# A change to a kernel

A Trainium2 kernel in raw Bass. Each change is traced through the code before it is run; then its result is given, and at the end why.

## The inputs

From the reference program:

~~~python
D_MODEL = 1024
BATCH = 1
SEQ = 512
DEPTH = 2
GRID_W = 64
CTX_LEN = 256
Q_BLOCK = 128
ROPE_THETA = 10000.0
EPS = 1e-6
GQA_HEADS = 6
GQA_KV_HEADS = 2
GQA_HEAD_DIM = 64
GQA_WIDTH = GQA_HEADS * GQA_HEAD_DIM
DIFF_HEADS = 4
DIFF_QK_DIM = 32
DIFF_V_DIM = 64
DIFF_WIDTH = DIFF_HEADS * DIFF_V_DIM
MLA_HEADS = 6
MLA_NOPE = 64
MLA_ROPE = 32
MLA_V = 64
MLA_Q_RANK = 192
MLA_KV_RANK = 128
MLA_WIDTH = MLA_HEADS * MLA_V
MIX_WIDTH = GQA_WIDTH + DIFF_WIDTH + MLA_WIDTH
IN_SIZES = (
    GQA_HEADS * GQA_HEAD_DIM,
    GQA_KV_HEADS * GQA_HEAD_DIM,
    GQA_KV_HEADS * GQA_HEAD_DIM,
    2 * DIFF_HEADS * DIFF_QK_DIM,
    2 * DIFF_HEADS * DIFF_QK_DIM,
    DIFF_HEADS * DIFF_V_DIM,
    MLA_Q_RANK,
    MLA_KV_RANK,
    MLA_ROPE,
    GQA_WIDTH,
    DIFF_WIDTH,
    MLA_WIDTH,
)
IN_COLS = int(sum(IN_SIZES))
IN_SPLITS = tuple(int(s) for s in np.cumsum(IN_SIZES)[:-1])
DEEPNORM_ALPHA = (2.0 * DEPTH) ** 0.25
DEEPNORM_BETA = (8.0 * DEPTH) ** -0.25
def setup_inputs(seed: int = 0) -> dict:
    key = jax.random.key(seed)
    ks = jax.random.split(key, 21)
    def nrm(k, shape, s):
        return jax.random.normal(k, shape, jnp.float32) * s
    def gain(k, shape):
        return 1.0 + 0.02 * jax.random.normal(k, shape, jnp.float32)
    return {
        "x": nrm(ks[0], (BATCH, SEQ, D_MODEL), 1.0),
        "c": nrm(ks[1], (BATCH, D_MODEL), 1.0),
        "ctx": nrm(ks[2], (BATCH, CTX_LEN, D_MODEL), 1.0),
        "c_ctx": nrm(ks[3], (D_MODEL,), 1.0),
        "w_ada": nrm(ks[4], (DEPTH, D_MODEL, 3 * D_MODEL), 0.5 * D_MODEL ** -0.5),
        "b_ada": nrm(ks[5], (DEPTH, 3 * D_MODEL), 0.02),
        "w_in": nrm(ks[6], (DEPTH, D_MODEL, IN_COLS), D_MODEL ** -0.5),
        "gqa_q_g": gain(ks[7], (DEPTH, GQA_HEAD_DIM)),
        "gqa_k_g": gain(ks[8], (DEPTH, GQA_HEAD_DIM)),
        "diff_lq1": nrm(ks[9], (DEPTH, DIFF_QK_DIM), 0.1),
        "diff_lk1": nrm(ks[10], (DEPTH, DIFF_QK_DIM), 0.1),
        "diff_lq2": nrm(ks[11], (DEPTH, DIFF_QK_DIM), 0.1),
        "diff_lk2": nrm(ks[12], (DEPTH, DIFF_QK_DIM), 0.1),
        "diff_subln_g": gain(ks[13], (DEPTH, DIFF_V_DIM)),
        "mla_q_g": gain(ks[14], (DEPTH, MLA_Q_RANK)),
        "w_uq": nrm(ks[15], (DEPTH, MLA_Q_RANK, MLA_HEADS * (MLA_NOPE + MLA_ROPE)), MLA_Q_RANK ** -0.5),
        "mla_kv_g": gain(ks[16], (DEPTH, MLA_KV_RANK)),
        "w_ukv": nrm(ks[17], (DEPTH, MLA_KV_RANK, MLA_HEADS * (MLA_NOPE + MLA_V)), MLA_KV_RANK ** -0.5),
        "w_out": nrm(ks[18], (DEPTH, MIX_WIDTH, D_MODEL), DEEPNORM_BETA * MIX_WIDTH ** -0.5),
        "ln_g": gain(ks[19], (DEPTH, D_MODEL)),
        "ln_b": nrm(ks[20], (DEPTH, D_MODEL), 0.02),
    }
def setup_inputs(seed=0):
    import zlib
    import numpy as np
    out = dict(_drawn_inputs(seed))
    spreads = {}
    factors = {'ctx': 6.198,
     'c_ctx': 3.474,
     'b_ada': 8.0,
     'gqa_q_g': 8.0,
     'gqa_k_g': 8.0,
     'diff_lq1': 8.0,
     'diff_lk1': 8.0,
     'diff_lq2': 8.0,
     'diff_lk2': 8.0,
     'diff_subln_g': 8.0,
     'mla_q_g': 8.0,
     'w_uq': 8.0,
     'mla_kv_g': 8.0,
     'w_ukv': 4.22}
    for name, (base, spread) in spreads.items():
        noise = np.random.default_rng([zlib.crc32(name.encode()), seed]).standard_normal(out[name].shape)
        drawn = base * np.exp(spread * noise) if base else spread * noise
        out[name] = __import__('jax').numpy.asarray(drawn.astype(out[name].dtype))
    for name, factor in factors.items():
        out[name] = (out[name] * factor).astype(out[name].dtype)
    return out
~~~

## The kernel

This version passes the check below. Parts that the changes do not touch are left out, as marked.

~~~python
import math
from contextlib import ExitStack
import numpy as np
import concourse.bass as bass
from concourse import mybir
F32 = mybir.dt.float32
F32R = mybir.dt.float32r
ACT = mybir.ActivationFunctionType
ALU = mybir.AluOpType
AX = mybir.AxisListType
P = 128
D = 1024
KD = D // P
DEPTH = 2
NCTX, NLAT = 256, 512
NTOK = NCTX + NLAT
TILES = NTOK // P
CT = NCTX // P
# ... lines 19 to 21 left out
GROUPS = [list(range(CT)), list(range(CT, TILES))]
# ... lines 23 to 31 left out
CHUNK_ORDER = [0, 1, 2, 4, 3, 5]
RANK_Q, RANK_KV = 192, 128
UQ = 96
NUNIT = 20
NSLOT = 4
# ... lines 37 to 56 left out
def count(keys):
    return {k: n + 1 for n, k in enumerate(keys)}
# ... lines 59 to 62 left out
    return [("tc", L, j, g) for j in range(4) for g in range(2)
            if not (L == DEPTH - 1 and g == 0 and j < 2)]
def layer_uses(L):
# ... lines 66 to 73 stand in the diff
            before += transposed_blocks(L, 0)
        if c == 4:
            before += transposed_blocks(L, 4)
# ... lines 77 to 83 stand in the diff
for _L in range(DEPTH):
    _b, _a = layer_uses(_L)
    USES += _b
# ... lines 87 to 98 stand in the diff
    PIECES += [("ukv", _L, 0, 0)] + [("uq", _L, j, 0) for j in range(2)]
    SLICES += [("ukv", _L, 0, 0)] + [("uq", _L, j, 0) for j in range(2)]
    PIECES += [("out", _L, h, kp) for h in range(2) for kp in range(KD // 2)]
    SLICES += [("out", _L, h, k) for h in range(2) for k in range(KD)]
PIECE = {k: n for n, k in enumerate(PIECES)}
NRAW = 3
N_SLICE = count(SLICES)
RING_SLICES = [s for s in SLICES if s[0] == "in" or (s[0] == "out" and s[2] == 0)]
RING_AT = {s: n for n, s in enumerate(RING_SLICES)}
N_USED = count([s for s in RING_SLICES if s[3] < KD - 1])
NW = 3
def piece_of(s):
# ... lines 111 to 121 stand in the diff
    ROOTS += [("gqa", _L, t) for t in range(TILES)]
    ROOTS += [("mla", _L, t) for t in range(TILES)]
    ROOTS += [("diff", _L, u) for u in range(7, 14, 2)]
# ... lines 125 to 133 left out
for _L in range(DEPTH):
    for _i in STEPS:
# ... lines 136 to 156 left out
STACKED = {}
for _n, (_L, _u) in enumerate(UNITS):
    STACKED[_n] = STACKED.get(_n - NSLOT, 0) + 16 * DMAS[family(_u)]
# ... lines 160 to 165 stand in the diff
        def sem(name):
            return stack.enter_context(nc.semaphore(name))
        area_a = sb("area_a", [P, 2 * KD * NTOK], F32R)
        area_b = sb("area_b", [P, KD * NTOK])
        area_g = sb("area_g", [P, TILES, D])
# ... lines 171 to 173 left out
        w_raw = sb("w_raw", [P, NRAW, 2, 512])
        ukv = sb("ukv", [P, 2, 768], F32R)
        area_z = sb("area_z", [P, TILES, 512])
        parts = sb("parts", [P, 4, NTOK], F32R)
# ... lines 178 to 184 stand in the diff
        gains = sb("gains", [P, DEPTH, 2, 64])
        mgain = sb("mgain", [P, DEPTH, RANK_Q + RANK_KV])
        sgain = sb("sgain", [P, DEPTH, 64])
# ... lines 188 to 198 stand in the diff
        rstd = sb("rstd", [P, 48])
        half = sb("half", [P, 48])
        negmax = sb("negmax", [P, 2, TILES])
        m_row = sb("m_row", [TILES, 2, P], F32R)
        rec = sb("rec", [P, TILES])
        banks = stack.enter_context(nc.psum_tensor("banks", [P, 8, 512], F32))
        h_t = area_a[:].rearrange("p (s k n) -> p s k n", s=2, k=KD)
        slots = area_a[:].rearrange("p (s f n) -> p s f n", s=NSLOT, f=4)
        xb = area_b[:].rearrange("p (t d) -> p t d", t=TILES)
# ... lines 208 to 225 stand in the diff
        stored = sem("stored")
        pool_const = sem("pool_const")
        dve_const = sem("dve_const")
        w_hi = sem("w_hi")
        w_lo = sem("w_lo")
        w_used = sem("w_used")
        ada_used = sem("ada_used")
        filled = sem("filled")
        free_act = sem("free_act")
        free_dve = sem("free_dve")
        var_ready = sem("var_ready")
        root_ready = sem("root_ready")
        xn_ready = sem("xn_ready")
        h_ready = sem("h_ready")
# ... lines 240 to 261 left out
        lam_exp = sem("lam_exp")
        x_new = sem("x_new")
        scaled = sem("scaled")
# ... lines 265 to 272 stand in the diff
        N_XN = count([(L, t) for L in range(DEPTH) for t in range(TILES)])
        N_NEW = count([(L, t) for L in range(DEPTH) for t in q_tiles(L)])
        NX = [TILES * 16, TILES * 32, TILES * 32 + len(GROUPS[1]) * 16]
        DOTS = 2
        def stacked(eng, n):
# ... lines 278 to 284 stand in the diff
                    eng.wait_ge(free_dve, N_FREE_DVE[k])
                else:
                    eng.wait_ge(free_act, N_FREE_ACT[k])
        def tokens(g):
            return slice(GROUPS[g][0] * P, (GROUPS[g][-1] + 1) * P)
# ... lines 290 to 297 left out
        def _(sp):
            def x_rows(L, t):
                if L:
                    return x_mid[t * P:(t + 1) * P, :]
                return ctx_in[0, t * P:(t + 1) * P, :] if t < CT else x[0, (t - CT) * P:(t - CT + 1) * P, :]
            def load_piece(p):
# ... lines 304 to 326 stand in the diff
                        sp.dma_start(slot[:, :, at:at + w], src).then_inc(done, 16)
                        at += w
                elif kind == "uq":
                    sp.dma_start(slot[0:UQ].rearrange("p a n -> p (a n)")[:, 0:576],
                                 w_uq[L, a * UQ:(a + 1) * UQ, :]).then_inc(done, 16)
                elif kind == "ukv":
                    sp.dma_start(slot.rearrange("p a n -> p (a n)")[:, 0:768], w_ukv[L]).then_inc(done, 16)
# ... lines 334 to 343 stand in the diff
                sp.dma_start(rt[64:128, :], rope_t).then_inc(consts_in, 16)
                for L in range(DEPTH):
                    sp.dma_start(gains[:, L, 0, :], gqa_q_g[L].partition_broadcast(P)).then_inc(consts_in, 16)
                    sp.dma_start(gains[:, L, 1, :], gqa_k_g[L].partition_broadcast(P)).then_inc(consts_in, 16)
                    sp.dma_start(mgain[:, L, 0:RANK_Q], mla_q_g[L].partition_broadcast(P)).then_inc(consts_in, 16)
                    sp.dma_start(mgain[:, L, RANK_Q:], mla_kv_g[L].partition_broadcast(P)).then_inc(consts_in, 16)
                    sp.dma_start(sgain[:, L, :], subln_g[L].partition_broadcast(P)).then_inc(consts_in, 16)
                    for i in range(4):
                        sp.dma_start(lam_in[:, L, i, :], lam_vec[i][L].partition_broadcast(P)).then_inc(consts_in, 16)
            def move(dst, src):
                return sp.dma_start(dst.bitcast(F32), src.bitcast(F32))
            def load_unit(L, u):
                n = UN[L, u]
                s = slots[:, n % NSLOT]
                done = stack_in[n % NSLOT]
# ... lines 359 to 361 left out
                if family(u) == "gqa":
# ... lines 363 to 366 left out
                    rows = [(0, 0, 64, 0, r, q), (0, 64, 128, 1, r, q), (1, 0, 64, 0, r, q),
# ... lines 368 to 371 left out
                elif family(u) == "diff":
                    r = k = 32 * ((u - 6) % 4)
                    sp.wait_ge(split_lo, N_SPLIT[L, 6 if u < 10 else 10])
                    rows = [(0, 0, 32, 0, r, q), (0, 32, 64, 1, r, q), (0, 64, 96, 0, r, q),
# ... lines 376 to 379 left out
                else:
                    sp.wait_ge(free_dve, N_FREE_DVE[compressed_blocks(L)[-1]])
                    rows = []
# ... lines 383 to 386 left out
                for f, r0, r1, part, src, cols in rows:
                    move(s[r0:r1, f, cols], parts[src:src + w, part, cols]).then_inc(done, 16)
                if n == 0:
                    sp.wait_ge(dve_const, 1)
                move(one.rearrange("o (t n) -> o t n", n=P), across(ones_r[:], TILES)).then_inc(done, 16)
            def load_maxrow(L, u):
                n = UN[L, u]
                sp.wait_ge(mrow_ready, n + 1)
                nt = len(q_tiles(L))
                f = 1 if family(u) == "gqa" else 0
                row = ROW[family(u)]
# ... lines 398 to 411 stand in the diff
                        load_unit(L, i + 3)
                    if 0 <= i + 1 < NUNIT:
# ... lines 414 to 417 left out
                gs = range(2) if L < DEPTH - 1 else [1]
                sp.wait_ge(filled, USE["hT", L, list(gs)[0], 0] + 1)
                if L:
                    sp.wait_ge(stored, 16 * TILES)
# ... lines 422 to 427 stand in the diff
                    load_piece(p)
                if L < DEPTH - 1:
                    for p in [p for p in PIECES if p[1] == L + 1][:NRAW]:
# ... lines 431 to 436 stand in the diff
                q = RING_SLICES[n]
                if q in N_USED:
                    eng.wait_ge(w_used, N_USED[q])
                elif q[0] == "in":
                    eng.wait_ge(filled, USE["z", q[1], q[2], TILES - 1] + 1)
                else:
                    eng.wait_ge(filled, USE["y", q[1], 0, TILES - 1] + 1)
        def late_slice(k):
            area, at = (cmp_t, k) if k < 6 else (parts, k - 6)
            flat = area[:].rearrange("p a n -> p (a n)")
            return [flat[:, (2 * at + i) * 512:(2 * at + i + 1) * 512] for i in range(2)]
        def w_views(s):
            kind, L, a, k = s
            raw = w_raw[:, PIECE[piece_of(s)] % NRAW]
            if kind == "out" and a == 1:
                hi, lo = late_slice(k)
                return [(raw[:, k % 2, :], hi, lo)]
            if kind in ("in", "out"):
                w = WIDTH[a] if kind == "in" else 512
                slot = RING_AT[s] % NW
# ... lines 457 to 479 left out
        MAXROWS = {"gqa": 128, "diff": 96, "mla": 96}
# ... lines 481 to 484 left out
        NP = 3
        @block.tensor
        def _(pe):
            def three(dst, a, b, first=True, last=True):
# ... lines 489 to 524 stand in the diff
                    s = ("in", L, c_, k)
                    slot = RING_AT[s] % NW
                    pe.wait_ge(w_lo, N_SLICE[s])
                    for t in tiles:
                        use = ("z", L, c_, t)
# ... lines 530 to 536 stand in the diff
                        if k == KD - 1:
# ... lines 538 to 543 stand in the diff
                    freed(pe, use)
                    for i, t in enumerate(GROUPS[g]):
                        if (L, first // 2, t) in N_Z:
                            pe.wait_ge(z_ready, N_Z[L, first // 2, t])
                        else:
                            pe.wait_ge(free_act, N_FREE_ACT["z", L, first // 2, t])
                        mm = nc.tensor.transpose(bank(use)[:, i * P:(i + 1) * P],
                                                 area_z[:, t, (b - first) * P:(b - first + 1) * P], ident[:])
                    mm.then_inc(filled, 1)
            def turn_compressed(L):
                at = [(0, 96), (96, 192), (192, 320), (256, 352)]
                for use in compressed_blocks(L):
# ... lines 556 to 558 left out
                    for i, t in enumerate(GROUPS[g]):
                        pe.wait_ge(z_ready, N_Z[L, 3, t])
                        mm = nc.tensor.transpose(bank(use)[0:b - a, i * P:(i + 1) * P], area_z[:, t, a:b], ident[:])
# ... lines 562 to 683 left out
            def project_out(L):
                pe.wait_ge(gated, len([k for k in N_GATE if k[0] <= L]))
                gs = range(2) if L < DEPTH - 1 else [1]
# ... lines 687 to 703 stand in the diff
                    pe.wait_ge(w_lo, N_SLICE[s])
                    for t in q_tiles(L):
# ... lines 706 to 708 left out
                        pe.wait_ge(free_dve, N_FREE_DVE["hT", L, int(t >= CT), k])
                        mm = three(bank(use), [h_t[:, i, k, t * P:(t + 1) * P] for i in range(2)],
                                   [w_split[:, slot, i, :] for i in range(2)], k == 0, k == KD - 1)
                        if k == KD - 1:
                            mm.then_inc(filled, 1)
                    if k < KD - 1:
                        mm.then_inc(w_used, 1)
                for t in q_tiles(L):
                    use = ("y", L, 1, t)
                    freed(pe, use)
                    for k in range(KD):
                        pe.wait_ge(w_lo, N_SLICE["out", L, 1, k])
                        mm = three(bank(use), [h_t[:, i, k, t * P:(t + 1) * P] for i in range(2)],
                                   late_slice(k), k == 0, k == KD - 1)
                    mm.then_inc(filled, 1)
            pe.wait_ge(c_in, 32)
            pe.wait_ge(pool_const, 1)
# ... lines 726 to 735 stand in the diff
                mla_values(L)
                attend(L)
                project_out(L)
        @block.scalar
        def _(act):
            def copy(dst, src):
                return nc.scalar.activation(dst, src, ACT.Copy)
            def split_w(s):
                act.wait_ge(raw_in[PIECE[piece_of(s)] % NRAW], RAW_VALUE[piece_of(s)])
                w_slot_ready(act, s)
# ... lines 746 to 772 stand in the diff
                    act.wait_ge(filled, USE[use] + 1)
                    src = bank(use)[:, a:b]
                    if c_ == 1:
# ... lines 776 to 780 left out
                    op.then_inc(free_act, 1)
            def compressed_hi(L):
                for use in compressed_blocks(L):
                    _, _, j, g = use
                    act.wait_ge(filled, USE[use] + 1)
                    r0, r1, hi = [(0, 96, 0), (0, 96, 1), (0, 128, 4), (64, 96, 6)][j]
                    copy(cmp_t[r0:r1, hi, tokens(g)], bank(use)[r0:r1, 0:len(GROUPS[g]) * P]).then_inc(hi_ready, 1)
            def mla_copy(L, u):
# ... lines 789 to 791 left out
                for part in mla_parts(L):
                    r = N_RINGB[L, u, "mla", part] - 1
                    what, g = part
                    rows = P if what == "q" else 64
# ... lines 796 to 820 left out
            def exponent(L, u, step):
# ... lines 822 to 825 left out
                    act.wait_ge(p_used, e - NP)
                nc.scalar.activation(probs[:, (e - 1) % NP, :], banks[:, r % NP, :], ACT.Exp,
# ... lines 828 to 833 stand in the diff
                copy(o_t[0:65, lat], banks[0:65, 5, :]).then_inc(o_copied, 1)
            def copy_context(L, u):
                act.wait_ge(p_used, UNIT_END[UN[L, u]])
                copy(o_t[0:65, 0:NCTX], banks[0:65, 6, 0:NCTX]).then_inc(ctx_copied, 1)
# ... lines 838 to 864 left out
            def finish(L):
                gs = range(2) if L < DEPTH - 1 else [1]
                for g in gs:
                    for k in range(KD):
# ... lines 869 to 879 stand in the diff
                    act.wait_ge(x_new, N_NEW[L, t])
# ... lines 881 to 889 stand in the diff
                modulate(L)
                for s in chunks[0][NW:]:
# ... lines 892 to 913 left out
        def _(pool):
            seq = [0]
            def chain(op):
                seq[0] += 1
                op.then_inc(pool_seq, 1)
                pool.wait_ge(pool_seq, seq[0])
# ... lines 920 to 937 left out
            def split_block(L, u):
                pool.wait_ge(split_hi, N_SPLIT[L, u])
                qb, kb = blocks_of(u)
                op = nc.gpsimd.tensor_tensor(parts[:, 1, qcols(L)], qk_t[:, qb, qcols(L)],
                                             parts[:, 0, qcols(L)].bitcast(F32), ALU.subtract)
                if kb is not None:
# ... lines 944 to 955 stand in the diff
                for t in range(TILES):
                    root(("ln", L, t), slice(t, t + 1))
                chunks = [[("in", L, c_, k) for k in range(KD)] for c_ in CHUNK_ORDER]
# ... lines 959 to 981 left out
                        split_block(L, i + 4)
                out_slices = [s for s in SLICES if s[0] == "out" and s[1] == L]
# ... lines 984 to 990 stand in the diff
                    if n:
                        v = xb[:, ts[n - 1], :]
                        pool.wait_ge(scaled, N_NEW[L, ts[n - 1]])
                        nc.gpsimd.tensor_tensor(v, v, ends[:, 3, :], ALU.add).then_inc(x_new, 1)
        @block.vector
        def _(dve):
            seq = [0]
            def chain(op):
                seq[0] += 1
                op.then_inc(dve_seq, 1)
                dve.wait_ge(dve_seq, seq[0])
# ... lines 1002 to 1007 left out
            def normalize(x_tile, t, key):
                dve.wait_ge(root_ready, N_ROOT[key])
                return nc.vector.tensor_scalar(x_tile, x_tile, mean_var[:, t, 0:1], rstd[:, t:t + 1], ALU.subtract, ALU.mult)
# ... lines 1011 to 1169 left out
            def finish(L):
                gs = range(2) if L < DEPTH - 1 else [1]
                for g in gs:
                    for k in range(KD):
                        use = ("hT", L, g, k)
# ... lines 1175 to 1181 stand in the diff
                    dst = xb[:, t, h * 512:(h + 1) * 512]
                    dve.wait_ge(filled, USE[use] + 1)
                    nc.vector.tensor_tensor(scr[:, n % 2, :], bank(use), ends[:, int(t >= CT), h * 512:(h + 1) * 512],
                                            ALU.mult).then_inc(free_dve, 1)
                    dve.wait_ge(free_dve, N_FREE_DVE[use])
                    chain(nc.vector.scalar_tensor_tensor(out=dst, in0=dst, scalar=ALPHA, in1=scr[:, n % 2, :],
                                                         op0=ALU.mult, op1=ALU.add))
                def scale_row(t):
                    chain(normalize(xb[:, t, :], t, ("out", L, t)))
                    nc.vector.tensor_tensor(xb[:, t, :], xb[:, t, :], ends[:, 2, :], ALU.mult).then_inc(scaled, 1)
# ... lines 1192 to 1204 stand in the diff
                    for i in range(2):
                        at = 2 * L + i
                        op = nc.vector.tensor_tensor_reduce(out=scr[:, 0, 32 * at:32 * at + 32], in0=lam_in[:, L, 2 * i, :],
                                                            in1=lam_in[:, L, 2 * i + 1, :], scale=1.0, scalar=0.0, op0=ALU.mult,
# ... lines 1209 to 1244 stand in the diff
                attend(L)
                finish(L)
_INS = ["x", "c", "ctx", "c_ctx", "w_ada", "b_ada", "w_in", "gqa_q_g", "gqa_k_g", "diff_lq1", "diff_lk1", "diff_lq2",
        "diff_lk2", "diff_subln_g", "mla_q_g", "w_uq", "mla_kv_g", "w_ukv", "w_out", "ln_g", "ln_b"]
def rope_rows(dim):
    half = dim // 2
    freqs = (np.float32(10000.0) ** (-np.arange(0, half, 2, dtype=np.float32) / np.float32(half))).astype(np.float32)
    at = np.arange(NLAT)
# ... lines 1253 to 1258 left out
def kernel(**inputs):
# ... lines 1260 to 1268 left out
    for key, a in arrays.items():
        args[key] = nc.dram_tensor(key, a.shape, mybir.dt.from_np(a.dtype), kind="ExternalInput").ap()
# ... lines 1271 to 1278 left out
~~~

## The check

Each version is built for the chip and then run in the instruction-level simulator with its race detector on. The run must end, and the outputs must be finite and agree with the reference within bounds. A version can fail by a data race, a semaphore race, a deadlock, NaN or inf, wrong values, a read of memory that it has not written, or a refusal by the build. The simulator fills memory that was never written with NaN and refuses most reads of bytes that still belong to an earlier tile.

## Change 1, to the kernel above

~~~diff
--- before.py
+++ after.py
@@ -66,8 +66,7 @@
     before = []
     if L == 0:
         before.append(("cT", L))
-    before += [("ada", L, ch) for ch in range(6)] + [("adaT", L)]
-    before += [("xT", L, g, k) for g in range(2) for k in range(KD)]
+    before += [("xT", L, t, h) for t in range(TILES) for h in range(2)]
     for c in CHUNK_ORDER:
         before += [("z", L, c, t) for t in chunk_tiles(L, c)]
         if c == 1:
@@ -77,7 +76,6 @@
     before += compressed_blocks(L) + [("vm", L, t) for t in range(TILES)]
     gs = range(2) if L < DEPTH - 1 else [1]
     after = [("hT", L, g, k) for g in gs for k in range(KD)]
-    after += [("gt", L, g, h) for g in gs for h in range(2)]
     after += [("y", L, h, t) for h in range(2) for t in q_tiles(L)]
     return before, after
 USES, AFTER_ATTENTION = [], []
@@ -87,12 +85,13 @@
     AFTER_ATTENTION.append(len(USES))
     USES += _a
 USE = {k: n for n, k in enumerate(USES)}
-BY_DVE = ("tp", "tc", "hT", "y", "adaT")
+NBANK = 7
+ADA_BANK = 7
+BY_DVE = ("tp", "tc", "hT", "y")
 N_FREE_DVE = count([k for k in USES if k[0] in BY_DVE])
 N_FREE_ACT = count([k for k in USES if k[0] not in BY_DVE])
 PIECES, SLICES = [], []
 for _L in range(DEPTH):
-    PIECES += [("ada", _L, ch, kp) for ch in range(6) for kp in range(KD // 2)]
     for _c in CHUNK_ORDER:
         PIECES += [("in", _L, _c, kp) for kp in range(KD // 2)]
         SLICES += [("in", _L, _c, k) for k in range(KD)]
@@ -111,11 +110,22 @@
     return (s[0], s[1], s[2], s[3] // 2)
 def last_slice(p):
     return (p[0], p[1], p[2], 2 * p[3] + 1) if p[0] in ("in", "out") else p
-N_ADA = count([p for p in PIECES if p[0] == "ada" and p[3] < KD // 2 - 1])
 RAW_VALUE, _landed = {}, [0] * NRAW
 for _n, _p in enumerate(PIECES):
     _landed[_n % NRAW] += 16 * (len(CHUNKS[_p[2]]) if _p[0] == "in" else 1)
     RAW_VALUE[_p] = _landed[_n % NRAW]
+JOBS = ["shift_scale0", "gates", "shift_scale1"]
+NADA = 3
+ADA_PIECES = [(j, k) for j in range(len(JOBS)) for k in range(KD)]
+ADA_N = {p: n for n, p in enumerate(ADA_PIECES)}
+ADA_VALUE, _filled = {}, [0] * NADA
+for _n, _p in enumerate(ADA_PIECES):
+    _filled[_n % NADA] += 32 if _p[0] == 1 else 16
+    ADA_VALUE[_p] = _filled[_n % NADA]
+ADA_STEPS = {}
+for _i, _c in enumerate((0, 1, 2, 4)):
+    for _k in range(4):
+        ADA_STEPS[_c, 2 * _k + 1 if _i < 3 else 2 * _k] = ADA_PIECES[KD + 4 * _i + _k]
 ROOTS = []
 for _L in range(DEPTH):
     ROOTS += [("ln", _L, t) for t in range(TILES)]
@@ -160,6 +170,7 @@
 def hybrid_layers(nc, x, c, ctx_in, c_ctx, w_ada, b_ada, w_in, gqa_q_g, gqa_k_g, lam_vec, subln_g,
                   mla_q_g, w_uq, mla_kv_g, w_ukv, w_out, ln_g, ln_b, rope64, rope32, rope_t, out):
     x_mid = nc.dram_tensor("x_mid", (NTOK, D), F32).ap()
+    gate_mid = nc.dram_tensor("gate_mid", (DEPTH, 2, D), F32).ap()
     with ExitStack() as stack:
         def sb(name, shape, dt=F32):
             return stack.enter_context(nc.sbuf_tensor(name, shape, dt))
@@ -178,7 +189,7 @@
         o_t = sb("o_t", [P, D])
         o_v = sb("o_v", [P, 2, TILES, 64])
         scr = sb("scr", [P, 2, 512])
-        gate_row = sb("gate_row", [2, D])
+        late_bias = sb("late_bias", [P, 2, 512])
         r64 = sb("r64", [P, 2, TILES - CT, 64])
         r32 = sb("r32", [P, 2, TILES - CT, 32])
         rt = sb("rt", [P, NLAT])
@@ -188,11 +199,9 @@
         lam_in = sb("lam_in", [P, DEPTH, 4, 32])
         lam = sb("lam", [P, DEPTH, 4])
         ident = sb("ident", [P, P])
-        sel = sb("sel", [2, 2, P])
-        ones = sb("ones", [1, 2])
         ones_r = sb("ones_r", [1, P], F32R)
-        c_silu = sb("c_silu", [P, 16])
-        ada_col = sb("ada_col", [P, 16, 2])
+        c_silu = sb("c_silu", [P, KD, 32])
+        ada_col = sb("ada_col", [P, DEPTH, 16, 2])
         stats = sb("stats", [P, TILES, 2, 6])
         mean_var = sb("mean_var", [P, TILES, 2])
         var = sb("var", [P, 48])
@@ -208,18 +217,26 @@
         qk_t = area_b[:].rearrange("p (b n) -> p b n", b=8)
         gates = area_g
         ends = area_g[:].rearrange("p t d -> p (t d)").rearrange("p (t d) -> p t d", d=D)
-        ada_row = area_z[0:2].rearrange("p t n -> p (t n)")
+        bias_rows = [scr[:, 0, :], late_bias[:, 0, :], late_bias[:, 1, :]]
+        ada_rows = o_t[:].rearrange("p (b n) -> p b n", b=2)
+        ada_w = area_g[:].rearrange("p t d -> p (t d)").rearrange("p (s n) -> p s n", s=NADA)
         uq = w_split[0:UQ].rearrange("p a b n -> p (a b n)").rearrange("p (s j n) -> p s j n", s=2, j=2)
-        b_row = o_t[0:1].rearrange("p (b n) -> p b n", b=2)
         c_rows = scr[0:16, 1, 0:P]
         ROW = {"gqa": 64, "diff": 96, "mla": 96}
         def bank(use):
-            return banks[:, USE[use] % 8, :]
+            return banks[:, USE[use] % NBANK, :]
         consts_in = sem("consts_in")
         c_in = sem("c_in")
         x_in = sem("x_in")
         ends_in = sem("ends_in")
         bias_in = sem("bias_in")
+        ada_in = [sem(f"ada_in{i}") for i in range(NADA)]
+        ada_done = sem("ada_done")
+        ada_added = sem("ada_added")
+        ada_turned = sem("ada_turned")
+        ada_ready = sem("ada_ready")
+        gates_out = sem("gates_out")
+        modulated = sem("modulated")
         raw_in = [sem(f"raw_in{i}") for i in range(NRAW)]
         stack_in = [sem(f"stack_in{i}") for i in range(NSLOT)]
         mrow_in = [sem(f"mrow_in{i}") for i in range(NSLOT)]
@@ -265,8 +282,7 @@
         dve_seq = sem("dve_seq")
         act_seq = sem("act_seq")
         pool_seq = sem("pool_seq")
-        NH = [k for k in USES if k[0] == "xT"]
-        N_H = count([k[1:] for k in NH])
+        N_H = count([(L, k) for L in range(DEPTH) for k in range(KD)])
         N_Z = count([(L, c_, t) for L in range(DEPTH) for c_ in (0, 2, 3) for t in range(TILES)
                      if not (c_ == 2 and t < CT)])
         N_HI = count([k for k in USES if k[0] in ("tc", "hT")])
@@ -278,7 +294,7 @@
             for m in range(max(n - NSLOT + 1, 0), n + 1):
                 eng.wait_ge(stack_in[m % NSLOT], STACKED[m])
         def freed(eng, use):
-            n = USE[use] - 8
+            n = USE[use] - NBANK
             if n >= 0:
                 k = USES[n]
                 if k[0] in BY_DVE:
@@ -304,23 +320,10 @@
                 n = PIECE[p]
                 kind, L, a, kp = p
                 if n >= NRAW:
-                    q = PIECES[n - NRAW]
-                    if q[0] == "ada" and q in N_ADA:
-                        sp.wait_ge(ada_used, N_ADA[q])
-                    elif q[0] == "ada":
-                        sp.wait_ge(filled, USE[q[:3]] + 1)
-                    else:
-                        sp.wait_ge(w_lo, N_SLICE[last_slice(q)])
+                    sp.wait_ge(w_lo, N_SLICE[last_slice(PIECES[n - NRAW])])
                 slot = w_raw[:, n % NRAW]
                 done = raw_in[n % NRAW]
-                if kind == "ada":
-                    if kp == 0:
-                        if a >= 2:
-                            sp.wait_ge(filled, USE["ada", L, a - 2] + 1)
-                        sp.dma_start(b_row[:, a % 2, :], b_ada[L:L + 1, a * 512:(a + 1) * 512]).then_inc(bias_in, 16)
-                    src = w_ada[L, kp * 256:(kp + 1) * 256, a * 512:(a + 1) * 512]
-                    sp.dma_start(slot, src.rearrange("(k p) n -> p k n", k=2)).then_inc(done, 16)
-                elif kind == "in":
+                if kind == "in":
                     at = 0
                     for i, (c0, w) in enumerate(CHUNKS[a]):
                         src = w_in[L, kp * 256:(kp + 1) * 256, c0:c0 + w].rearrange("(k p) n -> p k n", k=2)
@@ -334,10 +337,41 @@
                 else:
                     src = w_out[L, kp * 256:(kp + 1) * 256, a * 512:(a + 1) * 512]
                     sp.dma_start(slot, src.rearrange("(k p) n -> p k n", k=2)).then_inc(done, 16)
+            def load_ada(j, k):
+                n = ADA_N[j, k]
+                if n >= NADA:
+                    sp.wait_ge(ada_used, n - NADA + 1)
+                slot, done = ada_w[:, n % NADA, :], ada_in[n % NADA]
+                rows = slice(k * P, (k + 1) * P)
+                if j == 1:
+                    for L in range(DEPTH):
+                        sp.dma_start(slot[:, L * D:(L + 1) * D], w_ada[L, rows, 2 * D:3 * D]).then_inc(done, 16)
+                else:
+                    sp.dma_start(slot, w_ada[j // 2, rows, 0:2 * D]).then_inc(done, 16)
+            def load_x(L, t):
+                sp.dma_start(xb[:, t, :], x_rows(L, t)).then_inc(x_in, 16)
+            def load_bias():
+                sp.wait_ge(pool_const, 1)
+                for j in range(4):
+                    r = slice(32 * j, 32 * j + 2)
+                    at, L, h = j * 512, j // 2, j % 2
+                    sp.dma_start(bias_rows[0][r, :], b_ada[0, at:at + 512].partition_broadcast(2)).then_inc(bias_in, 16)
+                    sp.dma_start(bias_rows[1][r, :], b_ada[L, 2 * D + h * 512:2 * D + h * 512 + 512].partition_broadcast(2)).then_inc(bias_in, 16)
+                    sp.dma_start(bias_rows[2][r, :], b_ada[1, at:at + 512].partition_broadcast(2)).then_inc(bias_in, 16)
             sp.dma_start(c_rows[0:8, :], c.rearrange("a (k p) -> (a k) p", p=P)).then_inc(c_in, 16)
             sp.dma_start(c_rows[8:16, :], c_ctx.rearrange("(k p) -> k p", p=P)).then_inc(c_in, 16)
-            for p in PIECES[:NRAW]:
-                load_piece(p)
+            load_ada(0, 0)
+            load_x(0, 0)
+            load_ada(0, 1)
+            load_x(0, 1)
+            load_ada(0, 2)
+            for t in range(2, TILES):
+                load_x(0, t)
+            load_bias()
+            for k in range(3, KD):
+                load_ada(0, k)
+                if k - 5 >= 0:
+                    load_piece(PIECES[k - 5])
             def load_consts():
                 sp.dma_start(r64[:].rearrange("p s t n -> p (s t) n"), rope64.rearrange("s (t p) n -> p (s t) n", p=P)).then_inc(consts_in, 16)
                 sp.dma_start(r32[:].rearrange("p s t n -> p (s t) n"), rope32.rearrange("s (t p) n -> p (s t) n", p=P)).then_inc(consts_in, 16)
@@ -398,14 +432,19 @@
                 dst = slots[row:row + 1, n % NSLOT, f, qcols(L)].rearrange("o (t n) -> o t n", t=nt)
                 move(dst, m_row[0:nt, n % 2, :]).then_inc(mrow_in[n % NSLOT], 16)
             for L in range(DEPTH):
-                for p in [p for p in PIECES if p[1] == L and p[0] != "out"][NRAW:]:
+                if L == 0:
+                    for k in range(NADA):
+                        load_ada(1, k)
+                    load_consts()
+                for n, p in enumerate([p for p in PIECES if p[1] == L and p[0] != "out"][NRAW:]):
                     load_piece(p)
-                    n = PIECE[p]
-                    if L == 0 and n % 3 == 2 and 5 <= n < 5 + 3 * TILES:
-                        t = n // 3 - 1
-                        sp.dma_start(xb[:, t, :], x_rows(0, t)).then_inc(x_in, 16)
-                    if p == ("ada", 0, 5, KD // 2 - 1):
-                        load_consts()
+                    if L == 0 and n + KD + NADA < len(ADA_PIECES):
+                        load_ada(*ADA_PIECES[n + KD + NADA])
+                    if L == 0 and n == len(ADA_PIECES) - KD - NADA:
+                        sp.wait_ge(ada_added, 2)
+                        for j in range(4):
+                            sp.dma_start(gate_mid[j // 2, :, (j % 2) * 512:(j % 2 + 1) * 512],
+                                         ada_rows[32 * j:32 * j + 2, 1, :]).then_inc(gates_out, 16)
                 sp.wait_ge(filled, USE["z", L, CHUNK_ORDER[-1], TILES - 1] + 1)
                 for i in STEPS:
                     if 0 <= i + 3 < NUNIT:
@@ -422,6 +461,9 @@
                 for t in q_tiles(L):
                     sp.dma_start(xb[:, t, :], x_rows(L, t)).then_inc(x_in, 16)
                 sp.wait_ge(filled, USE["hT", L, 1, KD - 1] + 1)
+                sp.wait_ge(gates_out, 64)
+                for g in gs:
+                    sp.dma_start(ends[:, g, :], gate_mid[L, 1 - g].partition_broadcast(P)).then_inc(ends_in, 16)
                 sp.dma_start(ends[:, 2, :], ln_g[L].partition_broadcast(P)).then_inc(ends_in, 16)
                 sp.dma_start(ends[:, 3, :], ln_b[L].partition_broadcast(P)).then_inc(ends_in, 16)
                 for p in [p for p in PIECES if p[0] == "out" and p[1] == L][NRAW:]:
@@ -431,6 +473,7 @@
                         load_piece(p)
             sp.wait_ge(stored, 16 * len(N_NEW))
         N_CONST = 16 * (3 + DEPTH * 9)
+        N_ENDS = [16 * 4, 16 * 7]
         def slice_used(eng, s):
             n = RING_AT[s] - NW
             if n >= 0:
@@ -489,36 +532,29 @@
                 nc.tensor.matmul(dst, a[0], b[0], start=first, stop=False)
                 nc.tensor.matmul(dst, a[0], b[1], start=False, stop=False)
                 return nc.tensor.matmul(dst, a[1], b[0], start=False, stop=last)
-            def ada(L):
-                for ch in range(6):
-                    use = ("ada", L, ch)
+            def ada_piece(j, k):
+                n = ADA_N[j, k]
+                if k == 0 and j:
+                    pe.wait_ge(ada_ready if j == 1 else ada_added, j)
+                pe.wait_ge(ada_in[n % NADA], ADA_VALUE[j, k])
+                for strip in range(4):
+                    mm = nc.tensor.matmul(banks[32 * strip:32 * strip + 32, ADA_BANK, :], c_silu[:, k, :],
+                                          ada_w[:, n % NADA, strip * 512:(strip + 1) * 512], start=(k == 0), stop=(k == KD - 1))
+                mm.then_inc(ada_used, 1)
+            def turn_ada(j):
+                pe.wait_ge(ada_added, j + 1)
+                for b in range(4):
+                    mm = nc.tensor.transpose(banks[:, ADA_BANK, b * P:(b + 1) * P], ada_rows[:, 0, b * P:(b + 1) * P], ident[:])
+                mm.then_inc(ada_turned, 1)
+            def turn_x(L, t):
+                pe.wait_ge(xn_ready, N_XN[L, t])
+                for h in range(2):
+                    use = ("xT", L, t, h)
                     freed(pe, use)
-                    pe.wait_ge(bias_in, 16 * (6 * L + ch + 1))
-                    nc.tensor.matmul(bank(use)[0:2, :], ones[0:1, 0:2], b_row[:, ch % 2, :], start=True, stop=False)
-                    for kp in range(KD // 2):
-                        p = ("ada", L, ch, kp)
-                        slot = PIECE[p] % NRAW
-                        pe.wait_ge(raw_in[slot], RAW_VALUE[p])
-                        for k in range(2):
-                            mm = nc.tensor.matmul(bank(use)[0:2, :], c_silu[:, 2 * kp + k::8], w_raw[:, slot, k, :],
-                                                  start=False, stop=(kp == KD // 2 - 1 and k == 1))
-                        mm.then_inc(ada_used if p in N_ADA else filled, 1)
-                use = ("adaT", L)
-                freed(pe, use)
-                pe.wait_ge(free_act, N_FREE_ACT["ada", L, 3])
-                for j in range(16):
-                    mm = nc.tensor.transpose(bank(use)[:, 2 * j:2 * j + 2], ada_row[:, j * P:(j + 1) * P], ident[0:2, 0:2])
-                mm.then_inc(filled, 1)
-            def turn_x(L):
-                for g in range(2):
-                    for t in GROUPS[g]:
-                        pe.wait_ge(xn_ready, N_XN[L, t])
-                    for k in range(KD):
-                        use = ("xT", L, g, k)
-                        freed(pe, use)
-                        for i, t in enumerate(GROUPS[g]):
-                            mm = nc.tensor.transpose(bank(use)[:, i * P:(i + 1) * P], xb[:, t, k * P:(k + 1) * P], ident[:])
-                        mm.then_inc(filled, 1)
+                    for i in range(4):
+                        k = 4 * h + i
+                        mm = nc.tensor.transpose(bank(use)[:, i * P:(i + 1) * P], xb[:, t, k * P:(k + 1) * P], ident[:])
+                    mm.then_inc(filled, 1)
             def project(L, c_):
                 tiles = chunk_tiles(L, c_)
                 for k in range(KD):
@@ -530,7 +566,7 @@
                         if k == 0:
                             freed(pe, use)
                         if c_ == CHUNK_ORDER[0]:
-                            pe.wait_ge(h_ready, N_H[L, int(t >= CT), k])
+                            pe.wait_ge(h_ready, N_H[L, k])
                         a, b = chunk_cols(L, c_, t)
                         mm = three(bank(use)[:, a:b], [h_t[:, i, k, t * P:(t + 1) * P] for i in range(2)],
                                    [w_split[:, slot, i, a:b] for i in range(2)], k == 0, k == KD - 1)
@@ -538,6 +574,8 @@
                             mm.then_inc(filled, 1)
                     if k < KD - 1:
                         mm.then_inc(w_used, 1)
+                    if L == 0 and (c_, k) in ADA_STEPS:
+                        ada_piece(*ADA_STEPS[c_, k])
             def turn_blocks(L, first):
                 for use in transposed_blocks(L, first):
                     _, _, b, g = use
@@ -687,17 +725,11 @@
                 for g in gs:
                     for k in range(KD):
                         use = ("hT", L, g, k)
-                        if USE[use] - 8 >= AFTER_ATTENTION[L]:
+                        if USE[use] - NBANK >= AFTER_ATTENTION[L]:
                             freed(pe, use)
                         for i, t in enumerate(GROUPS[g]):
                             mm = nc.tensor.transpose(bank(use)[:, i * P:(i + 1) * P], gates[:, t, k * P:(k + 1) * P], ident[:])
                         mm.then_inc(filled, 1)
-                for g in gs:
-                    for h in range(2):
-                        use = ("gt", L, g, h)
-                        freed(pe, use)
-                        nc.tensor.matmul(bank(use), sel[:, 1 - g, :], gate_row[:, h * 512:(h + 1) * 512],
-                                         start=True, stop=True).then_inc(filled, 1)
                 for k in range(KD):
                     s = ("out", L, 0, k)
                     slot = RING_AT[s] % NW
@@ -726,10 +758,18 @@
             nc.tensor.transpose(bank(("cT", 0))[:, 0:16], c_rows, ident[0:16, 0:16]).then_inc(filled, 1)
             pe.wait_ge(free_act, N_FREE_ACT["cT", 0])
             for L in range(DEPTH):
-                ada(L)
-                turn_x(L)
+                for t in range(TILES):
+                    if L == 0:
+                        ada_piece(0, t)
+                    turn_x(L, t)
+                if L == 0:
+                    for k in range(TILES, KD):
+                        ada_piece(0, k)
+                    turn_ada(0)
                 for c_ in CHUNK_ORDER:
                     project(L, c_)
+                    if L == 0 and c_ == 4:
+                        turn_ada(2)
                     if c_ in (1, 4):
                         turn_blocks(L, 0 if c_ == 1 else 4)
                 turn_compressed(L)
@@ -746,27 +786,24 @@
                 for raw, hi, lo in w_views(s):
                     op = copy(hi, raw)
                 op.then_inc(w_hi, 1)
-            def evacuate_ada(L):
-                for ch in range(6):
-                    use = ("ada", L, ch)
-                    act.wait_ge(filled, USE[use] + 1)
-                    dst = ada_row[:, ch * 512:(ch + 1) * 512] if ch < 4 else gate_row[:, (ch - 4) * 512:(ch - 3) * 512]
-                    copy(dst, bank(use)[0:2, :]).then_inc(free_act, 1)
+            def put_back(L):
+                for t in range(TILES):
+                    for h in range(2):
+                        use = ("xT", L, t, h)
+                        act.wait_ge(filled, USE[use] + 1)
+                        copy(xb[:, t, h * 512:(h + 1) * 512], bank(use)).then_inc(free_act, 1)
             def modulate(L):
-                act.wait_ge(free_dve, N_FREE_DVE["adaT", L])
-                for g in range(2):
-                    for k in range(KD):
-                        use = ("xT", L, g, k)
-                        n = N_H[L, g, k]
-                        n_tok = len(GROUPS[g]) * P
-                        act.wait_ge(filled, USE[use] + 1)
-                        if n > 2:
-                            act.wait_ge(h_ready, n - 2)
-                        nc.scalar.activation(area_z[:, n % 2, 0:n_tok], bank(use)[:, 0:n_tok], ACT.Identity,
-                                             bias=ada_col[:, k, 1 - g:2 - g], scale=ada_col[:, 8 + k, 1 - g:2 - g]).then_inc(free_act, 1)
+                act.wait_ge(free_act, N_FREE_ACT["xT", L, TILES - 1, 1])
+                act.wait_ge(ada_ready, 1 if L == 0 else 2)
+                for k in range(KD):
+                    for g in range(2):
+                        v = xb[:, GROUPS[g][0]:GROUPS[g][-1] + 1, k * P:(k + 1) * P]
+                        op = nc.scalar.activation(v, v, ACT.Identity, bias=ada_col[:, L, k, 1 - g:2 - g],
+                                                  scale=ada_col[:, L, 8 + k, 1 - g:2 - g])
+                    op.then_inc(modulated, 1)
             def evacuate_z(L, c_):
-                if c_ == CHUNK_ORDER[0]:
-                    act.wait_ge(h_ready, N_H[L, 1, KD - 1])
+                if L == 0 and c_ == 4:
+                    act.wait_ge(ada_used, len(ADA_PIECES))
                 for t in chunk_tiles(L, c_):
                     use = ("z", L, c_, t)
                     a, b = chunk_cols(L, c_, t)
@@ -828,6 +865,8 @@
                                      scale=SCALE[family(u)]).then_inc(p_ready, 1)
             def copy_latents(L, u):
                 n = UN[L, u]
+                if n == 0:
+                    act.wait_ge(gates_out, 64)
                 if n:
                     act.wait_ge(ot_filled, n)
                 act.wait_ge(p_used, LATENTS_END[n])
@@ -869,11 +908,6 @@
                         use = ("hT", L, g, k)
                         act.wait_ge(filled, USE[use] + 1)
                         copy(h_t[:, 0, k, tokens(g)], bank(use)[:, 0:len(GROUPS[g]) * P]).then_inc(hi_ready, 1)
-                for g in gs:
-                    for h in range(2):
-                        use = ("gt", L, g, h)
-                        act.wait_ge(filled, USE[use] + 1)
-                        copy(ends[:, g, h * 512:(h + 1) * 512], bank(use)).then_inc(free_act, 1)
                 for s in [s for s in SLICES if s[0] == "out" and s[1] == L]:
                     split_w(s)
                 for t in q_tiles(L):
@@ -881,9 +915,10 @@
                     dst = x_mid[t * P:(t + 1) * P, :] if L < DEPTH - 1 else out[0, (t - CT) * P:(t - CT + 1) * P, :]
                     act.dma_start(dst, xb[:, t, :]).then_inc(stored, 16)
             act.wait_ge(filled, 1)
-            nc.scalar.activation(c_silu[:], bank(("cT", 0))[:, 0:16], ACT.Silu).then_inc(free_act, 1)
+            nc.scalar.activation(c_silu[:, :, 0:2].rearrange("p k s -> p s k"),
+                                 bank(("cT", 0))[:, 0:16].rearrange("p (s k) -> p s k", s=2), ACT.Silu).then_inc(free_act, 1)
             for L in range(DEPTH):
-                evacuate_ada(L)
+                put_back(L)
                 chunks = [[("in", L, c_, k) for k in range(KD)] for c_ in CHUNK_ORDER]
                 for s in chunks[0][:NW]:
                     split_w(s)
@@ -944,12 +979,11 @@
                     op = nc.gpsimd.tensor_tensor(parts[:, 3, :], qk_t[:, kb, :], parts[:, 2, :].bitcast(F32), ALU.subtract)
                 op.then_inc(split_lo, 1)
             nc.gpsimd.memset(half[:], -0.5)
-            nc.gpsimd.memset(ones[:], 1.0)
+            nc.gpsimd.memset(c_silu[:], 0.0)
+            nc.gpsimd.memset(scr[:, 0, :], 0.0)
+            nc.gpsimd.memset(late_bias[:], 0.0)
             nc.gpsimd.memset(vals[:, :, :, 64:65], 1.0)
-            nc.gpsimd.memset(sel[:], 0.0)
             chain(nc.gpsimd.memset(ident[:], 0.0))
-            nc.gpsimd.affine_select(out=sel[:], in_=sel[:], compare_op=ALU.not_equal, fill=1.0, base=0,
-                                    pattern=[[-1, 2], [0, P]], channel_multiplier=1)
             nc.gpsimd.affine_select(out=ident[:], in_=ident[:], compare_op=ALU.not_equal, fill=1.0, base=0,
                                     pattern=[[-1, P]], channel_multiplier=1).then_inc(pool_const, 1)
             for L in range(DEPTH):
@@ -984,7 +1018,7 @@
                 for s in out_slices:
                     split_w(s)
                 ts = q_tiles(L)
-                pool.wait_ge(ends_in, 32 * (L + 1))
+                pool.wait_ge(ends_in, N_ENDS[L])
                 for n, t in enumerate(ts + [None]):
                     if t is not None:
                         root(("out", L, t), slice(t, t + 1))
@@ -1175,7 +1209,7 @@
                         dve.wait_ge(hi_ready, N_HI[use])
                         nc.vector.tensor_tensor(h_t[:, 1, k, tokens(g)], bank(use)[:, 0:len(GROUPS[g]) * P],
                                                 h_t[:, 0, k, tokens(g)].bitcast(F32), ALU.subtract).then_inc(free_dve, 1)
-                dve.wait_ge(free_act, N_FREE_ACT["gt", L, 1, 1])
+                dve.wait_ge(ends_in, N_ENDS[L])
                 dve.wait_ge(x_in, NX[1 + L])
                 def residual(h, n, t):
                     use = ("y", L, h, t)
@@ -1192,13 +1226,23 @@
                 ts = q_tiles(L)
                 for n, t in enumerate(ts):
                     residual(0, n, t)
-                dve.wait_ge(ends_in, 32 * (L + 1))
                 for n, t in enumerate(ts):
                     residual(1, n, t)
                     layer_stats(xb[:, t, :], t, ("out", L, t))
                     if n:
                         scale_row(ts[n - 1])
                 scale_row(ts[-1])
+            def add_bias(j):
+                dve.wait_ge(bias_in, 16 * 12)
+                dve.wait_ge(ada_used, KD * (j + 1))
+                nc.vector.tensor_tensor(ada_rows[:, j % 2, :], banks[:, ADA_BANK, :], bias_rows[j],
+                                        ALU.add).then_inc(ada_added, 1)
+            def ada_columns(j):
+                dve.wait_ge(ada_turned, j // 2 + 1)
+                turned = banks[:, ADA_BANK, :].rearrange("p (b j r) -> p j b r", b=4, j=4)
+                col = ada_col[:, j // 2].rearrange("p (j b) s -> p j b s", b=4)
+                nc.vector.tensor_copy(col[:, 0:2], turned[:, 0:2, :, 0:2])
+                nc.vector.tensor_scalar(col[:, 2:4], turned[:, 2:4, :, 0:2], 1.0, None, ALU.add).then_inc(ada_ready, 1)
             def lambda_dots():
                 dve.wait_ge(consts_in, N_CONST)
                 for L in range(DEPTH):
@@ -1209,36 +1253,40 @@
                                                             op1=ALU.add, accum_out=lam[:, L, i:i + 1])
                 op.then_inc(lam_dots, 1)
                 dve.wait_ge(lam_dots, 1)
+            X_LANDED = [16 * (t + 1) for t in range(TILES)]
             nc.vector.memset(ones_r[:].bitcast(F32), 1.0).then_inc(dve_const, 1)
             for L in range(DEPTH):
-                if L == 0:
-                    dve.wait_ge(x_in, NX[0])
-                else:
+                if L:
                     dve.wait_ge(x_new, len(N_NEW) - len(q_tiles(L)))
                 for t in range(TILES):
+                    if L == 0:
+                        dve.wait_ge(x_in, X_LANDED[t])
                     layer_stats(xb[:, t, :], t, ("ln", L, t))
+                    if L == 0:
+                        normalize(xb[:, t, :], t, ("ln", L, t)).then_inc(xn_ready, 1)
                 if L:
                     dve.wait_ge(stored, 16 * TILES)
-                for t in range(TILES):
-                    normalize(xb[:, t, :], t, ("ln", L, t)).then_inc(xn_ready, 1)
-                use = ("adaT", L)
-                dve.wait_ge(filled, USE[use] + 1)
-                turned = bank(use)[:, 0:32].rearrange("p (j s) -> p j s", s=2)
-                nc.vector.tensor_copy(ada_col[:, 0:8, :], turned[:, 0:8, :])
-                nc.vector.tensor_scalar(ada_col[:, 8:16, :], turned[:, 8:16, :], 1.0, None, ALU.add).then_inc(free_dve, 1)
-                for g in range(2):
-                    for k in range(KD):
-                        n = N_H[L, g, k]
-                        src = area_z[:, n % 2, 0:len(GROUPS[g]) * P]
-                        dve.wait_ge(free_act, N_FREE_ACT["xT", L, g, k])
-                        chain(nc.vector.tensor_copy(h_t[:, 0, k, tokens(g)], src))
-                        nc.vector.tensor_tensor(h_t[:, 1, k, tokens(g)], src, h_t[:, 0, k, tokens(g)].bitcast(F32),
-                                                ALU.subtract).then_inc(h_ready, 1)
+                    for t in range(TILES):
+                        normalize(xb[:, t, :], t, ("ln", L, t)).then_inc(xn_ready, 1)
+                if L == 0:
+                    add_bias(0)
+                    ada_columns(0)
+                for k in range(KD):
+                    dve.wait_ge(modulated, N_H[L, k])
+                    v = xb[:, :, k * P:(k + 1) * P]
+                    hi, lo = (h_t[:, i, k, :].rearrange("p (t n) -> p t n", n=P) for i in range(2))
+                    chain(nc.vector.tensor_copy(hi, v))
+                    nc.vector.tensor_tensor(lo, v, hi.bitcast(F32), ALU.subtract).then_inc(h_ready, 1)
                 if L == 0:
                     lambda_dots()
                 gqa_rows(L)
+                if L == 0:
+                    add_bias(1)
                 copy_blocks(L, 0)
                 diff_rows(L)
+                if L == 0:
+                    add_bias(2)
+                    ada_columns(2)
                 copy_blocks(L, 4)
                 mla_rows(L)
                 compressed_lo(L)
~~~

### Trace

1. The hunks in order.
- USES loses ada, adaT and gt. xT is now keyed (t, h).
- NBANK=7 replaces 8, and PSUM bank 7 becomes ADA_BANK.
- The ada entries leave PIECES. ADA_PIECES has 24 entries over 3 slots, with ADA_VALUE and ADA_STEPS.
- DRAM gate_mid and SBUF late_bias are new. sel, ones, gate_row and ada_row go. c_silu becomes [P,8,32] and ada_col [P,2,16,2].
- ada_rows views o_t, ada_w views area_g, and bias_rows view scr and late_bias.
- New semaphores are ada_in[3], ada_done, ada_added, ada_turned, ada_ready, gates_out and modulated.
- SP gets load_ada, load_x, load_bias, and the gate store and reload; N_ENDS is new beside N_CONST, for the `ends_in` waits of Pool and DVE.
- PE gets ada_piece, turn_ada and a per-tile turn_x.
- ACT gets put_back and an in-place modulate, plus waits in evacuate_z and copy_latents.
- Pool memsets change. DVE gets add_bias, ada_columns and the X_LANDED waits.

2. Ada arithmetic. Each strip writes `banks[32 * strip:32 * strip + 32, ADA_BANK, :]` from a [128,32] stationary and 512 moving columns. The start partitions 0/32/64/96 are column tiles, and the Trainium skill's PSUM page makes `start` clear only the bank's written quadrant, so the four groups do not disturb each other. Column 512j+128b+p lands, after transposing, at partition p and free index (b, 32j+s). `"p (b j r) -> p j b r"` reads it back to col 4j+b. Shifts are j 0–1, scales j 2–3, and s=0 is c, which `1 - g` selects for the latents. The values agree.

3. Unwritten bytes? c_silu, scr[:,0] and late_bias are memset before pool_const. `load_bias` waits on pool_const, and ACT's Silu follows the PE transpose, which also waits on it. All 128 rows of bank 7 are written by the four strips, so add_bias and the transposes read written data. lambda_dots overwrites scr[:,0] only after add_bias(0) on the same engine. ada_done is never used. That closes.

4. Bank 7 hand-over. Job 0 ends at ada_used 8, add_bias(0) gives ada_added 1, and turn_ada(0) waits for it. DVE's columns give ada_ready 1, and `pe.wait_ge(ada_ready if j == 1 else ada_added, j)` holds job 1 for that. Job 2 waits for ada_added 2, and turn_ada(2) for 3. Each PE write follows the DVE read. `freed` uses NBANK both ways; at most six z or y banks are open at once, so seven suffice. The attention ring's first waits are left out.

5. Ada deadlock? On SP the loop loads piece n+3, then ADA index n+11, which needs ada_used n+9, meaning index n+8. That index runs after slice 2n+1 in chunks 0–2, and piece n holding it is loaded. At n=0, index 8 runs after slice 1 in piece 0. At n=5, index 13 runs after slice 11 in piece 5. At n=12, index 20 runs after slice 24 in piece 12. All are loaded before the wait. At n=13 SP waits ada_added 2, which needs ada_used 16 after chunk 1 and DVE past gqa_rows; consts are loaded before. Index 16 (chunk 2, k=1) waits for the same add_bias(1), which precedes copy_blocks(L,0). ACT's wait for 24 in chunk 4 is met at k=6, before that chunk's k=7 fill. No cycle appears in these lines.

6. Overlays. ada_w shares area_g with gates; ACT's `act.wait_ge(ada_used, len(ADA_PIECES))` stands before chunk 4. Whether chunk 1's special case writes gates is in a left-out line. Row 1 of ada_rows is stored to gate_mid before `act.wait_ge(gates_out, 64)` allows copy_latents to overwrite o_t. The reload into ends waits for all 64 and for the last hT transpose. N_ENDS is 4 DMAs (64), then 3 more (112): gs has two groups, then one. Those sums match.

7. The new path through xb. DVE normalizes tile t, and PE transposes half h after xn_ready. ACT's put_back overwrites the same 512 columns after that half's `filled`, which rides on the last of four transposes; the other half's columns are untouched. modulate waits for the last free_act, then runs in place by k. DVE waits modulated N_H[L,k] = 8L+k+1 before splitting. qk_t, over the same area, is written by DVE only after those reads. Ordered.

8. x_in itself. Before, DVE waited `NX[0]`, which is 96, the whole of six loads. Now it runs `dve.wait_ge(x_in, X_LANDED[t])` with 16, 32, 48, 64, 80, 96. Can the first be met by increments other than load_x(0,0)'s? SP issues load_x(0,0), load_ada(0,1), load_x(0,1), load_ada(0,2), then the loads for t=2..5. Nothing stands between them: `load_ada` waits only when n >= NADA, so n=1 and n=2 wait for nothing, and load_x has no wait at all. All six loads may be in flight, and each adds 16 to one x_in.

9. Does the issuing queue order their completion? The skill's DMA page says no: SP's DMAs spread over 16 engines that finish independently, completion is not FIFO per issuing engine, and two DMAs in flight on one semaphore can satisfy an earlier count with the later one's partial increments. With load 0 at 15 and load 1 at 1, x_in is 16. `layer_stats(xb[:, 0, :], ...)` then reads while one engine's rows of tile 0 are still landing. The same holds at 32 through 80; only 96 is a full count. So five waits can be met by different sets of increments.

10. Is there another line that orders tile t's landing before the read? layer_stats for t=0 is preceded on DVE only by the ones_r memset. root_ready and xn_ready come after the stats. ada_in counts other DMAs. Nothing closes it.

11. Do other new counters share that fault? ada_in has one semaphore per slot, and a slot is reloaded only after ada_used; job 1's two halves are waited as a full 32. bias_in is waited at 16*12, gates_out at 64, ends_in at whole totals with layer 1's loads far behind layer 0's waits. These are safe, which leaves x_in as the only partial count.

12. Weighing. The arithmetic, bank hand-overs, overlays and SP order hold in the printed lines. The x_in waits at 16 to 80 are ambiguous from the first DVE wait on, in every build, and the race detector should meet them early. The remaining doubt is whether it treats loads of one queue as ordered. The forecast is a semaphore race at DVE's first x_in wait, with the torn read of xb as its consequence.

Verdict before the run: it fails with a semaphore race (chance of passing: 22 in 100).

### Result

The version failed with a semaphore race.

~~~text
SemaphoreRace: DVE (I-9456) waits for semaphore $102 x_in >= 16, which can be met by SP (I-55) (incremented it to 16) and also by SP (I-62) (incremented it to 96): on hardware the wait may pass after either.
~~~

## Trying a fix

Steps 8 to 10 found it: DVE's wait for x_in at 16 is `X_LANDED[0]`; SP's I-55 reaches 16, while I-62, reaching 96, belongs to the same six unordered loads. Each tile needs its own semaphore, with NX recounted for x_in's remaining reloads.

~~~diff
--- before.py
+++ after.py
@@ -229,4 +229,5 @@
         c_in = sem("c_in")
         x_in = sem("x_in")
+        x_tile_in = [sem(f"x_tile_in{i}") for i in range(TILES)]
         ends_in = sem("ends_in")
         bias_in = sem("bias_in")
@@ -289,5 +290,5 @@
         N_XN = count([(L, t) for L in range(DEPTH) for t in range(TILES)])
         N_NEW = count([(L, t) for L in range(DEPTH) for t in q_tiles(L)])
-        NX = [TILES * 16, TILES * 32, TILES * 32 + len(GROUPS[1]) * 16]
+        NX = [0, TILES * 16, TILES * 16 + len(GROUPS[1]) * 16]
         DOTS = 2
         def stacked(eng, n):
@@ -350,5 +351,5 @@
                     sp.dma_start(slot, w_ada[j // 2, rows, 0:2 * D]).then_inc(done, 16)
             def load_x(L, t):
-                sp.dma_start(xb[:, t, :], x_rows(L, t)).then_inc(x_in, 16)
+                sp.dma_start(xb[:, t, :], x_rows(L, t)).then_inc(x_tile_in[t], 16)
             def load_bias():
                 sp.wait_ge(pool_const, 1)
@@ -1254,5 +1255,4 @@
                 op.then_inc(lam_dots, 1)
                 dve.wait_ge(lam_dots, 1)
-            X_LANDED = [16 * (t + 1) for t in range(TILES)]
             nc.vector.memset(ones_r[:].bitcast(F32), 1.0).then_inc(dve_const, 1)
             for L in range(DEPTH):
@@ -1261,5 +1261,5 @@
                 for t in range(TILES):
                     if L == 0:
-                        dve.wait_ge(x_in, X_LANDED[t])
+                        dve.wait_ge(x_tile_in[t], 16)
                     layer_stats(xb[:, t, :], t, ("ln", L, t))
                     if L == 0:
~~~

Each of the six semaphores receives one load's 16 and is waited once at 16, so no other load can meet that wait. x_in then counts only the residual reloads: 96 in layer 0 and 160 after layer 1's four, which the new NX states. Six more semaphores should fit. The remaining risk is a left-out use of NX or x_in, or a fault hidden behind this early stop, such as an overlay of o_t or area_g. Chance of passing: 80 in 100.

The patched version passed the check.

The run confirms that six per-tile semaphores and the recounted `NX` (96, then 160) satisfy the check together; no hunk was tested alone, and the patched version was not run on a chip. The patch cures the fault and adds no extra order: each `layer_stats` still waits only for its own tile, so the change keeps its per-tile start. It costs six more semaphores. Waiting for the whole 96 before tile 0, as the earlier kernel did, would also remove this race, but it would give up the per-tile start; that was not run.

## Why change 1 failed

The deciding rule rests on the Trainium skill's DMA page: a DMA's increments come from engines that finish independently, and DMAs of one issuing engine need not complete in order, so where DMAs share a semaphore and none is held back until another's full count is waited for, of that semaphore's counts only a total that needs every one of them proves that a particular one has landed. The earlier kernel waited for that total, `dve.wait_ge(x_in, NX[0])`.

A run on a chip could read stale data: the page reports stale partitions measured on trn2 when in-flight DMAs shared a semaphore. This kernel's own harm was not run.

The trace in hindsight. Steps 8 and 9 decided it, and they hold when recounted, as do the ada indices, `N_ENDS` (64, 112) and `N_H` = 8L+k+1.

Step 12's open doubt, whether loads of one queue count as ordered, is settled by the message, since both DMAs it names are SP's.

Step 4 left the attention ring's first waits open, and step 6 chunk 1's special case; both lie in left-out lines. Step 7's claim that DVE writes `qk_t` only after those reads also rests partly on unprinted lines. The patched version runs these parts unchanged and passed, which settles them for the check only.

To carry over. When a wait for the total of several DMAs on one semaphore is split into a wait per DMA, check whether a later DMA can be in flight before the earlier one's full count is waited for; a cumulative threshold then does not identify the DMA.
